# Windowed-attention score matmuls: head-to-slot placement in the two-bank PSUM score tile and the issue order of high and low products

A Trainium2 kernel in Tile, reviewed for correctness before it was run.

## The reference

~~~python
import math
import jax, jax.numpy as jnp
from jax import lax
import numpy as np
D_MODEL = 1024
BATCH = 1
SEQ = 4096
DEPTH = 1
DEC_BATCH = 8
DEC_SEQ = 1
PAST_LEN = 4096
PAGE_SIZE = 128
D_MIX = D_MODEL
D_RNN = D_MIX // 2
N_RNN_BLOCKS = 8
RNN_BLOCK = D_RNN // N_RNN_BLOCKS
CONV_W = 4
LRU_C = 8.0
D_ATT = D_MIX - D_RNN
HEAD_DIM = 64
N_HEADS = D_ATT // HEAD_DIM
N_KV_HEADS = 2
GROUP = N_HEADS // N_KV_HEADS
KV_DIM = N_KV_HEADS * HEAD_DIM
WINDOW = 128
N_BUCKETS = 32
MAX_DISTANCE = 128
EPS = 1e-6
NEG_INF = -1e30
SPLITS = (D_RNN, 2 * D_RNN, 2 * D_RNN + D_ATT, 2 * D_RNN + D_ATT + KV_DIM, 2 * D_RNN + D_ATT + 2 * KV_DIM)
D_IN = 2 * D_RNN + 2 * D_ATT + 2 * KV_DIM
kernel_name = 'hymba_rglru_swa_sink_decode_step'
def rms_norm(x, g):
    xf = x.astype(jnp.float32)
    y = xf * lax.rsqrt(jnp.mean(xf * xf, axis=-1, keepdims=True) + EPS)
    return (y * g.astype(jnp.float32)).astype(x.dtype)
def t5_bucket(dist):
    dist = jnp.maximum(dist, 0)
    max_exact = N_BUCKETS // 2
    d = jnp.maximum(dist, 1).astype(jnp.float32)
    large = max_exact + (jnp.log(d / max_exact) / math.log(MAX_DISTANCE / max_exact)
                         * (N_BUCKETS - max_exact)).astype(jnp.int32)
    large = jnp.minimum(large, N_BUCKETS - 1)
    return jnp.where(dist < max_exact, dist, large)
def rel_bias_from_dist(dist, rel_bias):
    b = rel_bias.astype(jnp.float32)[t5_bucket(dist)]
    return jnp.moveaxis(b, -1, 0).reshape(N_KV_HEADS, GROUP, *dist.shape)
def softmax_with_sink(s, sinks):
    sk = jnp.broadcast_to(sinks.astype(jnp.float32).reshape(N_KV_HEADS, GROUP, 1, 1), s.shape[:-1] + (1,))
    p = jax.nn.softmax(jnp.concatenate([s, sk], axis=-1), axis=-1)
    return p[..., :-1]
def window_attention_prompt(q, k, v, sinks, rel_bias):
    B, S = q.shape[:2]
    nb = S // WINDOW
    qb = q.astype(jnp.float32).reshape(B, nb, WINDOW, N_KV_HEADS, GROUP, HEAD_DIM) * (HEAD_DIM ** -0.5)
    pad = jnp.zeros((B, WINDOW, N_KV_HEADS, HEAD_DIM), jnp.float32)
    kp = jnp.concatenate([pad, k.astype(jnp.float32)], axis=1).reshape(B, nb + 1, WINDOW, N_KV_HEADS, HEAD_DIM)
    vp = jnp.concatenate([pad, v.astype(jnp.float32)], axis=1).reshape(B, nb + 1, WINDOW, N_KV_HEADS, HEAD_DIM)
    kb = jnp.concatenate([kp[:, :-1], kp[:, 1:]], axis=2)
    vb = jnp.concatenate([vp[:, :-1], vp[:, 1:]], axis=2)
    qi = jnp.arange(WINDOW)[:, None]
    kj = jnp.arange(2 * WINDOW)[None, :]
    dist = qi + WINDOW - kj
    band = (dist >= 0) & (dist < WINDOW)
    has_prev = (jnp.arange(nb)[:, None, None] > 0) | (kj >= WINDOW)[None]
    mask = band[None] & has_prev
    bias = rel_bias_from_dist(dist, rel_bias)
    s = jnp.einsum('bnqhgd,bnkhd->bnhgqk', qb, kb) + bias[None, None]
    s = jnp.where(mask[None, :, None, None], s, NEG_INF)
    p = softmax_with_sink(s, sinks)
    o = jnp.einsum('bnhgqk,bnkhd->bnqhgd', p, vb)
    return o.reshape(B, S, D_ATT)
def window_attention_sample(q, k, v, k_buf, v_buf, sinks, rel_bias):
    B, T = q.shape[:2]
    wb = k_buf.shape[1]
    kc = jnp.concatenate([k_buf.astype(k.dtype), k], axis=1)
    vc = jnp.concatenate([v_buf.astype(v.dtype), v], axis=1)
    qf = q.astype(jnp.float32).reshape(B, T, N_KV_HEADS, GROUP, HEAD_DIM) * (HEAD_DIM ** -0.5)
    qi = jnp.arange(T)[:, None]
    kj = jnp.arange(wb + T)[None, :]
    dist = qi + wb - kj
    mask = (dist >= 0) & (dist < WINDOW)
    bias = rel_bias_from_dist(dist, rel_bias)
    s = jnp.einsum('bqhgd,bkhd->bhgqk', qf, kc.astype(jnp.float32)) + bias[None]
    s = jnp.where(mask[None, None, None], s, NEG_INF)
    p = softmax_with_sink(s, sinks)
    o = jnp.einsum('bhgqk,bkhd->bqhgd', p, vc.astype(jnp.float32))
    return o.reshape(B, T, D_ATT), kc[:, T:], vc[:, T:]
def causal_conv(x, conv_state, w, b):
    T = x.shape[1]
    xp = jnp.concatenate([conv_state.astype(x.dtype), x], axis=1)
    y = b.astype(x.dtype) + w[0].astype(x.dtype) * xp[:, 0:T]
    for tap in range(1, CONV_W):
        y = y + w[tap].astype(x.dtype) * xp[:, tap:tap + T]
    return y, xp[:, T:]
def rg_lru(x, h0, w_a, b_a, w_x, b_x, lam):
    B, T, _ = x.shape
    xf = x.astype(jnp.float32)
    xb = xf.reshape(B, T, N_RNN_BLOCKS, RNN_BLOCK)
    r = jax.nn.sigmoid(jnp.einsum('btni,nij->btnj', xb, w_a.astype(jnp.float32)).reshape(B, T, D_RNN)
                       + b_a.astype(jnp.float32))
    i = jax.nn.sigmoid(jnp.einsum('btni,nij->btnj', xb, w_x.astype(jnp.float32)).reshape(B, T, D_RNN)
                       + b_x.astype(jnp.float32))
    log_a = -LRU_C * r * jax.nn.softplus(-lam.astype(jnp.float32))
    a = jnp.exp(log_a)
    bx = jnp.sqrt(-jnp.expm1(2.0 * log_a)) * (i * xf)
    def combine(left, right):
        a1, b1 = left
        a2, b2 = right
        return a1 * a2, a2 * b1 + b2
    a_cum, b_cum = lax.associative_scan(combine, (a, bx), axis=1)
    h = a_cum * h0.astype(jnp.float32)[:, None] + b_cum
    return h, h[:, -1]
def decoder_layer(x, conv_state, h0, k_buf, v_buf, win_buf, rel_bias,
                  norm_pre, norm_post, w_in, conv_w, conv_b, w_gate_a, b_gate_a,
                  w_gate_x, b_gate_x, lru_lambda, attn_sinks, w_out):
    B, T, _ = x.shape
    xn = rms_norm(x, norm_pre)
    proj = jnp.einsum('btd,de->bte', xn, w_in.astype(xn.dtype))
    x_rnn, g_rnn, q, k, v, g_att = jnp.split(proj, SPLITS, axis=-1)
    xc, new_conv = causal_conv(x_rnn, conv_state, conv_w, conv_b)
    h, h_last = rg_lru(xc, h0, w_gate_a, b_gate_a, w_gate_x, b_gate_x, lru_lambda)
    rnn_out = h * jax.nn.silu(g_rnn.astype(jnp.float32))
    q = q.reshape(B, T, N_HEADS, HEAD_DIM)
    k = k.reshape(B, T, N_KV_HEADS, HEAD_DIM)
    v = v.reshape(B, T, N_KV_HEADS, HEAD_DIM)
    if k_buf is None:
        att = window_attention_prompt(q, k, v, attn_sinks, rel_bias)
        new_k, new_v = k[:, T - win_buf:], v[:, T - win_buf:]
    else:
        att, new_k, new_v = window_attention_sample(q, k, v, k_buf, v_buf, attn_sinks, rel_bias)
    att_out = att * jax.nn.silu(g_att.astype(jnp.float32))
    mix = jnp.concatenate([rnn_out, att_out], axis=-1).astype(x.dtype)
    out = jnp.einsum('bte,ed->btd', mix, w_out.astype(x.dtype))
    y = x + rms_norm(out, norm_post)
    return y, new_conv, h_last, new_k, new_v
def setup_inputs(seed: int = 0) -> dict:
    key = jax.random.key(seed)
    ks = jax.random.split(key, 20)
    win_buf = min(WINDOW, PAST_LEN)
    nrm = jax.random.normal
    x_prompt = nrm(ks[0], (BATCH, SEQ, D_MODEL), jnp.float32)
    x_sample = nrm(ks[1], (DEC_BATCH, DEC_SEQ, D_MODEL), jnp.float32)
    state_conv = nrm(ks[2], (DEPTH, DEC_BATCH, CONV_W - 1, D_RNN), jnp.float32)
    state_rnn = 0.5 * nrm(ks[3], (DEPTH, DEC_BATCH, D_RNN), jnp.float32)
    cache_k_win = nrm(ks[4], (DEPTH, DEC_BATCH, win_buf, N_KV_HEADS, HEAD_DIM), jnp.float32)
    cache_v_win = nrm(ks[5], (DEPTH, DEC_BATCH, win_buf, N_KV_HEADS, HEAD_DIM), jnp.float32)
    norm_pre = 1.0 + 0.05 * nrm(ks[6], (DEPTH, D_MODEL), jnp.float32)
    norm_post = 1.0 + 0.05 * nrm(ks[7], (DEPTH, D_MODEL), jnp.float32)
    w_in = nrm(ks[8], (DEPTH, D_MODEL, D_IN), jnp.float32) * D_MODEL ** -0.5
    conv_w = nrm(ks[9], (DEPTH, CONV_W, D_RNN), jnp.float32) * CONV_W ** -0.5
    conv_b = 0.01 * nrm(ks[10], (DEPTH, D_RNN), jnp.float32)
    w_gate_a = nrm(ks[11], (DEPTH, N_RNN_BLOCKS, RNN_BLOCK, RNN_BLOCK), jnp.float32) * RNN_BLOCK ** -0.5
    b_gate_a = 0.01 * nrm(ks[12], (DEPTH, D_RNN), jnp.float32)
    w_gate_x = nrm(ks[13], (DEPTH, N_RNN_BLOCKS, RNN_BLOCK, RNN_BLOCK), jnp.float32) * RNN_BLOCK ** -0.5
    b_gate_x = 0.01 * nrm(ks[14], (DEPTH, D_RNN), jnp.float32)
    a0 = jax.random.uniform(ks[15], (DEPTH, D_RNN), jnp.float32, minval=0.9, maxval=0.999)
    s = a0 ** (1.0 / LRU_C)
    lru_lambda = jnp.log(s) - jnp.log1p(-s)
    attn_sinks = 0.5 * nrm(ks[16], (DEPTH, N_HEADS), jnp.float32)
    rel_bias = 0.1 * nrm(ks[17], (N_BUCKETS, N_HEADS), jnp.float32)
    w_out = nrm(ks[18], (DEPTH, D_MIX, D_MODEL), jnp.float32) * D_MIX ** -0.5
    return {'x_prompt': x_prompt, 'x_sample': x_sample, 'state_conv': state_conv, 'state_rnn': state_rnn,
            'cache_k_win': cache_k_win, 'cache_v_win': cache_v_win,
            'norm_pre': norm_pre, 'norm_post': norm_post, 'w_in': w_in, 'conv_w': conv_w, 'conv_b': conv_b,
            'w_gate_a': w_gate_a, 'b_gate_a': b_gate_a, 'w_gate_x': w_gate_x, 'b_gate_x': b_gate_x,
            'lru_lambda': lru_lambda, 'attn_sinks': attn_sinks, 'rel_bias': rel_bias, 'w_out': w_out}
def reference(x_prompt, x_sample, state_conv, state_rnn, cache_k_win, cache_v_win,
              norm_pre, norm_post, w_in, conv_w, conv_b, w_gate_a, b_gate_a, w_gate_x, b_gate_x,
              lru_lambda, attn_sinks, rel_bias, w_out):
    win_buf = cache_k_win.shape[2]
    y_prompt, y_sample = x_prompt, x_sample
    conv_p, rnn_p, kw_p, vw_p = [], [], [], []
    conv_s, rnn_s, kw_s, vw_s = [], [], [], []
    for l in range(DEPTH):
        lw = (norm_pre[l], norm_post[l], w_in[l], conv_w[l], conv_b[l], w_gate_a[l], b_gate_a[l],
              w_gate_x[l], b_gate_x[l], lru_lambda[l], attn_sinks[l], w_out[l])
        zc = jnp.zeros((y_prompt.shape[0], CONV_W - 1, D_RNN), y_prompt.dtype)
        zh = jnp.zeros((y_prompt.shape[0], D_RNN), jnp.float32)
        y_prompt, c, h, kw, vw = decoder_layer(y_prompt, zc, zh, None, None, win_buf, rel_bias, *lw)
        conv_p.append(c)
        rnn_p.append(h)
        kw_p.append(kw)
        vw_p.append(vw)
        y_sample, c, h, kw, vw = decoder_layer(y_sample, state_conv[l], state_rnn[l], cache_k_win[l],
                                               cache_v_win[l], win_buf, rel_bias, *lw)
        conv_s.append(c)
        rnn_s.append(h)
        kw_s.append(kw)
        vw_s.append(vw)
    new_conv_prompt = jnp.stack(conv_p)
    new_rnn_prompt = jnp.stack(rnn_p)
    new_k_win_prompt = jnp.stack(kw_p)
    new_v_win_prompt = jnp.stack(vw_p)
    new_conv_sample = jnp.stack(conv_s)
    new_rnn_sample = jnp.stack(rnn_s)
    new_k_win_sample = jnp.stack(kw_s)
    new_v_win_sample = jnp.stack(vw_s)
    return (y_prompt, y_sample, new_conv_prompt, new_rnn_prompt, new_k_win_prompt, new_v_win_prompt,
            new_conv_sample, new_rnn_sample, new_k_win_sample, new_v_win_sample)
_drawn_inputs = setup_inputs
def setup_inputs(seed=0):
    import zlib
    import numpy as np
    out = dict(_drawn_inputs(seed))
    spreads = {}
    factors = {'b_gate_a': 8.0, 'b_gate_x': 8.0, 'attn_sinks': 8.0, 'rel_bias': 3.755}
    for name, (base, spread) in spreads.items():
        noise = np.random.default_rng([zlib.crc32(name.encode()), seed]).standard_normal(out[name].shape)
        drawn = base * np.exp(spread * noise) if base else spread * noise
        out[name] = __import__('jax').numpy.asarray(drawn.astype(out[name].dtype))
    for name, factor in factors.items():
        out[name] = (out[name] * factor).astype(out[name].dtype)
    return out
~~~

## The kernel before

This version failed with a data race:

~~~text
PsumBankConflict: PSUM bank conflict (core 0): PE WRITE(S_0_0_0_5844) and the earlier PE WRITE(S_0_0_0_5844) both use PSUM bank 1, partitions 0-31, and nothing orders them: the earlier instruction is PE instruction #2760 and engine PE is only synchronized with PE instructions through #2748. PSUM collision: two Tensor Engine matmuls from different row tiles (stationary operands at SBUF partitions 64 and 0, tiling mode 64x128) write the same PSUM bank quadrant (partitions 0-127 and 0-127) without ordering. The PE array runs different row tiles of one tiling mode concurrently; on trn2 this is NRT error 1004 (PSUM_COLLISION) at 4 or more fp32 columns per matmul and silently wrong sums at 1-2 columns. Order the two with a semaphore wait, or put them on different banks. (neuron-cc's scheduler fences such pairs, in a pass concourse does not run; Tile serializes the accesses to each PSUM bank.)
Prior Instruction I-5850 :  PE Matmult out=[dt.float32@S_0_0_0_5844_set+896:[[1024, 128], [1, 128]]] in=[dt.float32r@kt_0_5779_set+131712:[[2048, 64], [1, 128]], dt.float32r@sq_0_1_5838_set+49536:[[768, 64], [1, 128]]] start_tensor_calc=False stop_tensor_calc=True tile_size=(64, 128) tile_position=(64, 0) 
[cut]
~~~

Parts that the change does not touch are left out, as marked.

~~~python
import math
from contextlib import ExitStack
import concourse.bass as bass
import concourse.tile as tile
from concourse import mybir
from concourse.masks import make_identity
from concourse._compat import with_exitstack
F32 = mybir.dt.float32
F32R = mybir.dt.float32r
U8 = mybir.dt.uint8
AF = mybir.ActivationFunctionType
ALU = mybir.AluOpType
P = 128
D = 1024
KD = D // P
DR = 512
HD = 64
NH = 8
EPS = 1e-6
BIG = 1e30
NSAMP = 8
SEQ = 4096
STEP = 384
A_ORDER = "P1 L P0 P2 R1 X0 R0 P3 X1 R2 X2 R3 S X3".split()
B_FIRST = "V Q0 K Q1 U00 U01 Q2 Q3 G0 U02 U10 G1 U11 U12 M00 M01 G2 G3 M02 X M10 M11 M12".split()
B_ORDER = "Q0 Q1 K Q2 V U00 U01 Q3 U02 U10 G0 U11 G2 G1 M00 M01 M02 U12 G3 M10 M11 M12 X".split()
# ... lines 27 to 31 left out
def hymba_kernel(ctx: ExitStack, tc: tile.TileContext, ins, outs):
# ... lines 33 to 43 left out
    NCH = len(chunks)
    act = nc.scalar.activation
    const = ctx.enter_context(tc.tile_pool(name="const", bufs=1))
    wpool = ctx.enter_context(tc.tile_pool(name="wpool", bufs=8))
    xpool = ctx.enter_context(tc.tile_pool(name="xpool", bufs=12))
    stage = ctx.enter_context(tc.tile_pool(name="stage", bufs=2))
    dram = ctx.enter_context(tc.tile_pool(name="dram", bufs=1, space=bass.MemoryType.DRAM))
    pcms = [tc.tile_pool(name=n, bufs=1, space=bass.MemoryType.PSUM) for n in ("psa0", "psa1", "psa2")]
    ps = [c.__enter__() for c in pcms]
    def ps_mm(n):
        if phase[0] == "A":
            return ps[0].tile([P, 512], F32, tag="mm", name=n, bufs=4)
        return ps[2].tile([P, 512], F32, tag="mm", name=n, bufs=2)
    def ps_s(n):
        if phase[0] == "A":
            return ps[1].tile([P, 1024], F32, tag="s", name=n, bufs=1)
        return ps[0].tile([P, 1024], F32, tag="s", name=n, bufs=2)
    def ps_t(n):
        if phase[0] == "A":
            return ps[2].tile([P, 512], F32, tag="t", name=n, bufs=2)
        return ps[1].tile([P, 512], F32, tag="t", name=n, bufs=1)
    def ps_v(n):
        if phase[0] == "A":
            return ps_t(n)
        return ps[1].tile([P, 512], F32, tag="v", name=n, bufs=1)
    phase = ["A"]
    xT_d = [dram.tile([P, 2, KD, n + s], F32, name=f"xT_d{i}") for i, (_, n, s) in enumerate(chunks)]
    mix_d = [dram.tile([P, KD, n + s], F32, name=f"mix_d{i}") for i, (_, n, s) in enumerate(chunks)]
    rb_d = dram.tile([NH, 256], F32, name="rb_d")
    ident = const.tile([P, P], F32, name="ident")
    make_identity(nc, ident)
    def load_w(src, n, pool, bufs=None, spare=None, eng=nc.vector, fast=False):
        ws = (spare or stage).tile([P, KD, P], F32, tag="ws", name=f"ws_{n}")
        nc.sync.dma_start(ws, src)
        wh = pool.tile([P, KD, P], F32R, tag="wh", name=f"wh_{n}", bufs=bufs)
        wl = pool.tile([P, KD, P], F32R, tag="wl", name=f"wl_{n}", bufs=bufs)
# ... lines 80 to 84 left out
        return wh, wl
    def load_w_in(m, pool=None, bufs=None, spare=None, eng=nc.vector, fast=False):
        return load_w(w_in_v[:, :, m * P:(m + 1) * P], f"in{m}", pool or wpool, bufs, spare, eng, fast)
    def load_w_out(e):
        return load_w(w_out_v[:, e, :].rearrange("p (k c) -> p k c", c=P), f"out{e}", wpool, eng=nc.gpsimd)
    def mm3(out, wh, wl, xh, xl, first, last):
        nc.tensor.matmul(out, wh, xh, start=first, stop=False)
        nc.tensor.matmul(out, wh, xl, start=False, stop=False)
# ... lines 93 to 98 left out
    mhalf = const.tile([P, 1], F32, name="mhalf")
# ... lines 100 to 103 left out
    def root(pool, ss, rows, n):
        rs = pool.tile([P, 1], F32, tag="rs", name=f"rs_{n}", bufs=4)
        nc.gpsimd.tensor_tensor(rs[:rows], ss[:rows], mhalf[:rows], op=ALU.pow)
        return rs
    def load_A(pool, ci):
# ... lines 109 to 113 left out
        for j, (src, rows, off) in enumerate(tiles):
            xs = pool.tile([P, D], F32, tag="xs", name=f"xs_{ci}_{j}", bufs=4)
            nc.sync.dma_start(xs[:rows], src)
            ss = pool.tile([P, 1], F32, tag="ss", name=f"ss_{ci}_{j}", bufs=4)
            if ci == 0 and j == 1:
                sq = pal.tile([P, D], F32, tag="uu", name=f"sq_{ci}_{j}", bufs=1)
                nc.vector.tensor_tensor_reduce(sq[:rows], xs[:rows], xs[:rows], op0=ALU.mult, op1=ALU.add,
                                               scale=1.0 / D, scalar=0.0, accum_out=ss[:rows])
            else:
                sq = pool.tile([P, D], mybir.dt.bfloat16, tag="sq", name=f"sq_{ci}_{j}", bufs=1)
# ... lines 124 to 131 left out
    def prep_A(ci, xn, ks, out):
        t0, npt, ns = chunks[ci]
        W = npt + ns
        for k in ks:
# ... lines 136 to 138 left out
            h = xpool.tile([P, STEP], F32R, tag="xh", name=f"xh_{ci}_{k}")[:, :W]
            l = xpool.tile([P, STEP], F32R, tag="xl", name=f"xl_{ci}_{k}")[:, :W]
# ... lines 141 to 145 left out
    def split_x(src, W, n, on_act=False, half=False):
        h = xpool.tile([P, STEP], F32R, tag="xh", name=f"xh_{n}")
        l = xpool.tile([P, STEP], F32R, tag="xl", name=f"xl_{n}")
        if on_act:
            act(h[:, :W], src, AF.Copy, scale=0.5 if half else 1.0)
        else:
            nc.vector.tensor_copy(h[:, :W], src)
        if half:
            nc.vector.scalar_tensor_tensor(l[:, :W], src, 0.5, h[:, :W], op0=ALU.mult, op1=ALU.subtract)
        else:
            nc.vector.tensor_sub(l[:, :W], src, h[:, :W])
        return h[:, :W], l[:, :W]
    cms = [tc.tile_pool(name=n, bufs=1) for n in ("pa_late", "pa", "prep")]
    pal, pa, prep = [c.__enter__() for c in cms]
    xn = load_A(prep, 0)
    def project2(w1, w2, xs, W, n, wait=False):
        p1, p2 = ps_mm(n + "_1"), ps_mm(n + "_2")
        if wait:
            for low in (False, True):
                for k in range(KD):
                    for pm, w in ((p1, w1), (p2, w2)):
                        if low:
                            nc.tensor.matmul(pm[:, :W], w[1][:, k, :], xs[0][k], start=False, stop=k == KD - 1)
                        else:
                            nc.tensor.matmul(pm[:, :W], w[0][:, k, :], xs[0][k], start=k == 0, stop=False)
                            nc.tensor.matmul(pm[:, :W], w[0][:, k, :], xs[1][k], start=False, stop=False)
            return p1, p2
        for k in range(KD):
# ... lines 174 to 176 left out
    grow = stage.tile([KD, P], F32, tag="xf", name="grow", bufs=4)
    nc.sync.dma_start(grow, norm_pre.rearrange("o (k p) -> (o k) p", p=P))
    cp0 = ps_t("cp0")
    nc.tensor.transpose(cp0[:, 0:KD], grow, ident[:KD, :KD])
    gpre = const.tile([P, KD], F32, name="gpre")
    nc.vector.tensor_copy(gpre, cp0[:, 0:KD])
    AORDER = [m for item in A_ORDER if item[0] == "P" for m in (int(item[1]), 4 + int(item[1]))]
    wA = {m: load_w_in(m, eng=nc.gpsimd, fast=True) for m in AORDER[:2]}
    xA = ([], [])
    prep_A(0, xn, range(KD), xA)
    crow = stage.tile([32, P], F32, tag="xf", name="crow", bufs=4)
# ... lines 188 to 192 left out
    cp = ps_t("cp")
    nc.tensor.transpose(cp[:, 0:32], crow, ident[:32, :32])
    cT = const.tile([P, 32], F32, name="cT")
    nc.vector.tensor_copy(cT, cp[:, 0:32])
# ... lines 197 to 199 left out
    hba = const.tile([P, 4], F32, name="hba")
    hbx = const.tile([P, 4], F32, name="hbx")
    nc.vector.tensor_scalar(hba, cT[:, 20:24], 0.5, None, op0=ALU.mult)
    nc.vector.tensor_scalar(hbx, cT[:, 24:28], 0.5, None, op0=ALU.mult)
    sp2 = const.tile([P, 4], F32, name="sp2")
    sp4n = const.tile([P, 4], F32, name="sp4n")
    spt = prep.tile([P, 20, 4], F32, name="spt")
# ... lines 207 to 213 left out
    z = spp.pop()
    nc.vector.tensor_scalar(z, u, 2.0, None, op0=ALU.add)
    rz = spp.pop()
    nc.vector.reciprocal(rz, z)
# ... lines 218 to 223 left out
    for j, c in enumerate((13.0, 11.0, 9.0, 7.0, 5.0, 3.0)):
        qn = spp.pop()
        nc.vector.scalar_tensor_tensor(qn, q, 1.0 / c, z2, op0=ALU.add, op1=ALU.mult)
        q = qn
    at = spp.pop()
    nc.vector.scalar_tensor_tensor(at, q, 1.0, zz, op0=ALU.add, op1=ALU.mult)
    rl = spp.pop()
    nc.vector.tensor_scalar(rl, nl, 0.0, None, op0=ALU.max)
    sp = spp.pop()
    nc.vector.scalar_tensor_tensor(sp, at, 2.0, rl, op0=ALU.mult, op1=ALU.add)
    nc.vector.tensor_scalar(sp2, sp, 2.0, None, op0=ALU.mult)
    nc.vector.tensor_scalar(sp4n, sp, -4.0, None, op0=ALU.mult)
# ... lines 236 to 238 left out
    def proj_A(pool, ci, c, ws, xs):
        t0, npt, ns = chunks[ci]
        W = npt + ns
        pm, pmg = project2(ws[c], ws[4 + c], xs, W, f"pr_{ci}_{c}", ci == 0 and c == AORDER[0])
        xr = pool.tile([P, STEP + 4], F32, tag="xr", name=f"xr_{ci}_{c}", bufs=3)
        if ci:
            nc.gpsimd.tensor_copy(xr[:, 0:3], xrprev[c])
        else:
            nc.gpsimd.memset(xr[:, 0:3], 0.0)
        act(xr[:, 3:3 + W], pm[:, :W], AF.Copy)
        xrprev[c] = const.tile([P, 3], F32, tag=f"xh{c}", name=f"xh_{ci}_{c}", bufs=2)
        nc.gpsimd.tensor_copy(xrprev[c], xr[:, npt:npt + 3])
        xc = pal.tile([P, STEP], F32, tag="xc", name=f"xc_{ci}_{c}", bufs=3)
        act(xc[:, :W], pm[:, :W], AF.Identity, scale=cw[:, 3, c:c + 1], bias=cb[:, c:c + 1])
        for t in range(3):
            nc.vector.scalar_tensor_tensor(xc[:, :npt], xr[:, t:t + npt], cw[:, t, c:c + 1], xc[:, :npt],
                                           op0=ALU.mult, op1=ALU.add)
        if ns:
            o = xc[:, npt:W]
            for t in range(3):
                nc.vector.scalar_tensor_tensor(o, scT[:, c, t, :], cw[:, t, c:c + 1], o, op0=ALU.mult, op1=ALU.add)
            nc.gpsimd.tensor_copy(xrs[:, c, :], xr[:, 3 + npt:3 + W])
        xk = pool.tile([P, 2, STEP], F32R, tag="xk", name=f"xk_{ci}_{c}", bufs=2)
# ... lines 262 to 264 left out
        th = pool.tile([P, STEP], F32, tag="thg", name=f"thg_{ci}_{c}", bufs=3)
        act(th[:, :W], pm[:, :W], AF.Tanh, scale=0.5)
        sg = pal.tile([P, STEP], F32, tag="sg", name=f"sg_{ci}_{c}", bufs=5)
        nc.vector.scalar_tensor_tensor(sg[:, :W], th[:, :W], 1.0, pm[:, :W], op0=ALU.add, op1=ALU.mult)
        return xc, xk, sg
    def rnn_A(pool, ci, c, uu, xc, xk, sg):
        t0, npt, ns = chunks[ci]
        W = npt + ns
        pg = ps_s(f"gt_{ci}_{c}")
        for g in range(2):
            o = pg[:, g * 512:g * 512 + W]
            mm3(o, gwh[:, 2 * c + g, :], gwl[:, 2 * c + g, :], xk[:, 0, :W], xk[:, 1, :W], True, True)
        def wt(tag, bufs=2, pool=pool):
            return pool.tile([P, STEP], F32, tag=tag, name=f"{tag}_{ci}_{c}", bufs=bufs)[:, :W]
        thr, thi = wt("thr", 3, pal), wt("thi", 4, pal)
        act(thr, pg[:, 0:W], AF.Tanh, scale=0.5, bias=hba[:, c:c + 1])
        act(thi, pg[:, 512:512 + W], AF.Tanh, scale=0.5, bias=hbx[:, c:c + 1])
        tt, aa = wt("tt", 2, pal), wt("aa", 4, pal)
        act(tt, thr, AF.Tanh, scale=sp2[:, c:c + 1], bias=sp2[:, c:c + 1])
        act(thr, thr, AF.Exp, scale=sp4n[:, c:c + 1], bias=sp4n[:, c:c + 1])
        nc.vector.scalar_tensor_tensor(thr, thr, 1.0, tt, op0=ALU.add, op1=ALU.mult)
        nc.gpsimd.tensor_scalar(aa, thr, -1.0, 1.0, op0=ALU.mult, op1=ALU.add)
        nc.vector.scalar_tensor_tensor(uu[:, c, :W], thr, 2.0, thr, op0=ALU.subtract, op1=ALU.mult)
        nc.vector.scalar_tensor_tensor(thi, thi, 1.0, xc[:, :W], op0=ALU.add, op1=ALU.mult)
        return aa, thi, sg
    def scan_A(pool, ci, uu, parts):
        t0, npt, ns = chunks[ci]
        W = npt + ns
        act(uu[:, :, :W], uu[:, :, :W], AF.Sqrt, scale=-0.25)
        for c, (aa, ix, sg) in enumerate(parts):
            nc.gpsimd.tensor_mul(ix, ix, uu[:, c, :W])
            hh = pal.tile([P, STEP], F32, tag="hh", name=f"hh_{ci}_{c}", bufs=4)
            nc.vector.tensor_tensor_scan(hh[:, :npt], aa[:, :npt], ix[:, :npt], hprev[c] if ci else 0.0,
                                         op0=ALU.mult, op1=ALU.add)
            hprev[c] = const.tile([P, 1], F32, tag=f"hl{c}", name=f"hl_{ci}_{c}", bufs=2)
            nc.gpsimd.tensor_copy(hprev[c], hh[:, npt - 1:npt])
# ... lines 301 to 307 left out
    xrs = const.tile([P, 4, NSAMP], F32, name="xrs")
    hs = const.tile([P, 4, NSAMP], F32, name="hs")
    scT = const.tile([P, 4, 3, NSAMP], F32, name="scT")
    h0T = const.tile([P, 4, NSAMP], F32, name="h0T")
    qz = const.tile([P, NSAMP, NH], F32, name="qz")
    ksT = const.tile([P, NSAMP], F32, name="ksT")
    vsT = const.tile([P, NSAMP], F32, name="vsT")
    sgS = const.tile([P, 4, NSAMP], F32, name="sgS")
    bneg = const.tile([P, NH, 130], F32, name="bneg")
    msk = const.tile([P, P], U8, name="msk")
    big = const.tile([P, 1], F32, name="big")
    bs = const.tile([NH, P], F32, name="bs")
    sk8 = const.tile([NH, 1], F32, name="sk8")
    def setup_bias(pool):
        oh = pool.tile([32, 256], F32, tag="misc", name="oh", bufs=1)
        nc.sync.dma_start(oh, onehot)
        rb = pool.tile([32, NH], F32, name="rb")
        nc.sync.dma_start(rb, rel_bias)
        nc.sync.dma_start(sk8, sinks.rearrange("o h -> h o"))
        pr = ps_t("pr_bias")
        nc.tensor.matmul(pr[:NH, 0:256], rb, oh, start=True, stop=True)
        rn = pool.tile([NH, 256], F32, tag="misc", name="rn", bufs=1)
        nc.vector.tensor_scalar(rn, pr[:NH, 0:256], -1.0, None, op0=ALU.mult)
# ... lines 331 to 333 left out
        rev = stage.tile([P, NH, P], F32, tag="ws", name="rev")
        nc.sync.dma_start(rev, bass.AP(tensor=r0.tensor, offset=r0.offset, ap=[[1, P], [256, NH], [1, P]]))
        anti = pool.tile([P, P], F32, tag="misc", name="anti", bufs=1)
        nc.gpsimd.memset(anti, 1.0)
        nc.gpsimd.affine_select(anti, anti, pattern=[[1, P]], compare_op=ALU.is_equal, fill=0.0, base=1 - P,
                                channel_multiplier=1)
        for half in range(2):
            pr2 = ps_t(f"pr_rev{half}")
            nc.tensor.matmul(pr2, anti, rev[:, 4 * half:4 * half + 4, :].rearrange("p h k -> p (h k)"),
                             start=True, stop=True)
            nc.vector.tensor_copy(bneg[:, 4 * half:4 * half + 4, 0:P], pr2.rearrange("p (h k) -> p h k", k=P))
        skb = pool.tile([P, NH], F32, name="skb")
        nc.sync.dma_start(skb, sinks.broadcast_to([P, NH]))
        nc.vector.tensor_scalar(bneg[:, :, P:P + 1], skb.rearrange("p (h o) -> p h o", o=1), -1.0, None, op0=ALU.mult)
        upper = pool.tile([P, P], F32, tag="misc", name="upper", bufs=1)
        nc.gpsimd.memset(upper, 1.0)
# ... lines 350 to 355 left out
    gwh = pa.tile([P, 8, P], F32R, name="gwh")
    gwl = pa.tile([P, 8, P], F32R, name="gwl")
    for i, m in enumerate(AORDER[2:], 2):
        wA[m] = load_w_in(m, spare=prep if i % 3 == 2 else None)
    gwf = pal.tile([P, 8, P], F32, tag="uu", name="gwf", bufs=1)
    nc.gpsimd.memset(gwf, 0.0)
# ... lines 362 to 367 left out
    scr = pa.tile([32, DR], F32, tag="misc", name="scr", bufs=1)
# ... lines 369 to 371 left out
    for c in range(4):
        nc.tensor.transpose(sps[:, c * 32:(c + 1) * 32], scr[:, c * P:(c + 1) * P], ident[:32, :32])
    spv = sps[:, 0:128].rearrange("p (c f) -> p c f", f=32)
    for c in range(4):
# ... lines 376 to 379 left out
    for ci in range(NCH):
        for item in A_ORDER:
# ... lines 382 to 385 left out
            elif f == "R":
                if "uu" not in s:
                    s["uu"] = pal.tile([P, 4, STEP], F32, tag="uu", name=f"uu_{ci}", bufs=1)
# ... lines 389 to 391 left out
            elif ci + 1 < NCH:
                if f == "L":
                    s["n"] = load_A(prep, ci + 1)
                else:
                    x = st[ci + 1].setdefault("x", ([], []))
                    prep_A(ci + 1, s["n"], (2 * c, 2 * c + 1), x)
# ... lines 398 to 401 left out
    def put_rows(views, rows, dst, n):
        pt = ps_t(f"pr_{n}")
        for c, v in enumerate(views):
            nc.tensor.transpose(pt[:rows, c * P:(c + 1) * P], v, ident)
        sb = stage.tile([P, 512], F32, tag="ws", name=f"rows_{n}")
        nc.vector.tensor_copy(sb[:rows], pt[:rows])
        nc.sync.dma_start(dst, sb[:rows])
    def put_states():
# ... lines 410 to 413 left out
        nc.sync.dma_start(o_convs[0, :, 0:2, :], st_conv[0, :, 1:3, :])
    def split_k(src, W, out, kv):
        r = slice(kv * HD, (kv + 1) * HD)
        for d in (lo, hi):
            act(out[d, kv, 0, P:P + W], src[r, :W], AF.Copy, scale=-0.125)
        for d in (lo, hi):
            nc.vector.scalar_tensor_tensor(out[d, kv, 1, P:P + W], src[r, :W], -0.125, out[r, kv, 0, P:P + W],
                                           op0=ALU.mult, op1=ALU.subtract)
    def load_x(ci):
        t0, npt, ns = chunks[ci]
        W = npt + ns
        out = ([], [])
        for k in range(KD):
            for i, tag in enumerate(("xh", "xl")):
                t = xpool.tile([P, STEP], F32R, tag=tag, name=f"{tag}_B{ci}_{k}")[:, :W]
# ... lines 429 to 431 left out
    def prep_B(ci, src, on_act, half=()):
        t0, npt, ns = chunks[ci]
        W = npt + ns
        xh, xl = [], []
        for k in range(KD):
            xf = stage.tile([P, STEP], F32, tag="xf", name=f"xf_{src.name}_{k}", bufs=4)
# ... lines 438 to 443 left out
    def chunk_B(ci, st, before):
        t0, npt, ns = chunks[ci]
        W = npt + ns
        nb = npt // P
        last = ci == NCH - 1
        def key():
            kt = pb.tile([P, 2, 2, P + STEP], F32R, tag="kt", name=f"kt_{ci}", bufs=2)
# ... lines 451 to 455 left out
            pm = project(wB[12], st["xs"], W, f"pk_{ci}")
            for kv in range(2):
                split_k(pm, npt, kt, kv)
            if ns:
                nc.vector.tensor_copy(ksT, pm[:, npt:W])
            if last:
                kl = pbl.tile([P, 2 * P], F32, tag="sh", name="kl", bufs=2)[:, :P]
                act(kl, pm[:, npt - P:npt], AF.Copy)
                pt = ps_t("pt_kl")
                nc.tensor.transpose(pt[:, 0:P], kl, ident)
                kr = pbl.tile([P, 2 * P], F32, tag="sh", name="kr", bufs=2)[:, :P]
                nc.vector.tensor_copy(kr, pt[:, 0:P])
                nc.sync.dma_start(o_kp.rearrange("o b j v d -> (o b j) (v d)"), kr)
        def value():
            pm = project(wB[13], st["xs"], W, f"pv_{ci}")
            vt = pb1.tile([P, STEP], F32, tag="vt", name=f"vt_{ci}", bufs=1)
# ... lines 472 to 475 left out
            for b in range(nb):
                nc.tensor.transpose(pv[:, b * P:(b + 1) * P], vt[:, b * P:(b + 1) * P], ident)
            st["vs"] = vs = [pb.tile([P, 2, 2, HD], F32R, tag="vs", name=f"vs_{ci}_{b}", bufs=6) for b in range(nb)]
            pvv = pv[:, 0:nb * P].rearrange("p (b v d) -> p b v d", v=2, d=HD)
# ... lines 480 to 483 left out
            if last:
                vr = pbl.tile([P, 2 * P], F32, tag="sh", name="vr", bufs=2)[:, :P]
                act(vr, pv[:, (nb - 1) * P:nb * P], AF.Copy)
                nc.sync.dma_start(o_vp.rearrange("o b j v d -> (o b j) (v d)"), vr)
        def query(c):
            pm = project(wB[8 + c], st["xs"], W, f"pq_{ci}_{c}")
            sq = pb1.tile([P, 2, STEP], F32R, tag="sq", name=f"sq_{ci}_{c}", bufs=4)
            act(sq[lo, 0, :npt], pm[lo, :npt], AF.Copy)
            act(sq[hi, 1, :npt], pm[hi, :npt], AF.Copy)
            nc.vector.tensor_sub(sq[hi, 0, :npt], pm[lo, :npt], sq[lo, 0, :npt])
            nc.vector.tensor_sub(sq[lo, 1, :npt], pm[hi, :npt], sq[hi, 1, :npt])
            if ns:
                kv = c // 2
                for par in range(2):
                    act(qz[kv * HD:(kv + 1) * HD, :, 2 * c + par], pm[par * HD:(par + 1) * HD, npt:W], AF.Copy,
                        scale=0.125)
            st["q", c] = sq
        def gate(c):
            pm = project(wB[14 + c], st["xs"], W, f"pga_{ci}_{c}")
            th = pbl.tile([P, STEP], F32, tag="thb", name=f"thb_{ci}_{c}", bufs=1)
            act(th[:, :W], pm[:, :W], AF.Tanh, scale=0.5)
            if c % 2 == 0:
                st["sg", c // 2] = pbl.tile([P, 2, STEP], F32, tag="sgb", name=f"sgb_{ci}_{c}", bufs=3)
            sg = st["sg", c // 2]
            nc.vector.scalar_tensor_tensor(sg[:, c % 2, :W], th[:, :W], 1.0, pm[:, :W], op0=ALU.add, op1=ALU.mult)
            if ns:
                nc.vector.tensor_copy(sgS[:, c], sg[:, c % 2, npt:W])
        def unit(kv, b):
            if b >= nb:
                return
            if b == 0:
                st["mx", kv] = pbl.tile([P, 2, STEP], F32, tag="mxb", name=f"mxb_{ci}_{kv}", bufs=2)
            kt, vs, mx = st["kt"], st["vs"], st["mx", kv]
            vprev = before["vs"][-1] if ci else None
            n = f"{ci}_{kv}_{b}"
            first = ci == 0 and b == 0
            S = ps_s(f"S_{n}").rearrange("p (h k) -> p h k", h=4)
            kr = slice(P, 2 * P) if first else slice(b * P, b * P + 2 * P)
            def score(g, low):
                c, par = kv * 2 + g // 2, g % 2
                r = ((lo, hi)[par]) if low else slice(0, P)
                nc.tensor.matmul(S[:, g, P:2 * P] if first else S[:, g, :],
                                 st["q", c][r, par, b * P:(b + 1) * P], kt[r, kv, int(low), kr],
                                 start=not low, stop=low, skip_group_check=True)
            for g, low in ((0, False), (2, False), (1, False), (3, False), (0, True), (3, True), (2, True), (1, True)):
                score(g, low)
            if not first:
                vp = vs[b - 1][:, kv] if b else vprev[:, kv]
                vx = pbl.tile([P, 3, 2, HD], F32R, tag="vx", name=f"vx_{n}", bufs=2)
                act(vx[lo, 0], vs[b][lo, kv], AF.Copy)
                act(vx[hi, 0], vp[hi], AF.Copy)
                for r in (lo, hi):
                    act(vx[r, 1], vp[lo], AF.Copy)
                    act(vx[r, 2], vp[hi], AF.Copy)
            tt = pb.tile([P, 4, 130], F32, tag="tt", name=f"tt_{n}", bufs=3)
            nc.gpsimd.tensor_copy(tt[:, :, P:P + 1], bneg[:, 4 * kv:4 * kv + 4, P:P + 1])
            own = S[:, :, P:2 * P]
            mb = msk.rearrange("p (o k) -> p o k", o=1).broadcast_to([P, 4, P])
            if first:
                dat = big.rearrange("p (o k) -> p o k", o=1).broadcast_to([P, 4, P])
            else:
                dat = S[:, :, 0:P]
            nc.vector.copy_predicated(own, mb, dat)
            nm = pb.tile([P, 4], F32, tag="nm", name=f"nm_{n}", bufs=4)
            for g in range(4):
                nc.vector.tensor_tensor_reduce(tt[:, g, 0:P], own[:, g, :], bneg[:, kv * 4 + g, 0:P], op0=ALU.add,
                                               op1=ALU.min, scale=1.0, scalar=3.0e38, accum_out=nm[:, g:g + 1])
            nc.vector.tensor_tensor(nm, nm, bneg[:, 4 * kv:4 * kv + 4, P], op=ALU.min)
            sm = pb.tile([P, 4], F32, tag="sm", name=f"sm_{n}", bufs=4)
            for g in range(4):
                act(tt[:, g, 0:P + 1], tt[:, g, 0:P + 1], AF.Exp, scale=-1.0, bias=nm[:, g:g + 1],
                    accum_out=sm[:, g:g + 1])
            ri = pb.tile([P, 4], F32, tag="ri", name=f"ri_{n}", bufs=4)
            nc.vector.reciprocal(ri, sm)
            pp = tt[:, :, 0:P]
            nc.vector.tensor_mul(pp, pp, ri.rearrange("p (h o) -> p h o", o=1).broadcast_to([P, 4, P]))
            pt = ps_t(f"pT_{n}")
            for g in range(4):
                nc.tensor.transpose(pt[:, g * P:(g + 1) * P], pp[:, g, :], ident)
            ph = pbl.tile([P, 4, P], F32R, tag="ph", name=f"ph_{n}", bufs=2)
            pl = pbl.tile([P, 4, P], F32R, tag="pl", name=f"pl_{n}", bufs=1)
            phs, pls = ph.rearrange("p h k -> p (h k)"), pl.rearrange("p h k -> p (h k)")
            act(phs, pt, AF.Copy)
            nc.vector.tensor_sub(pls, pt, phs)
            po = ps_v(f"po_{n}")
            if first:
                for i, w in enumerate((ph, pl)):
                    nc.tensor.matmul(po, vs[b][:, kv].rearrange("p l d -> p (l d)"),
                                     w.rearrange("p h k -> p (h k)"), start=i == 0, stop=i == 1)
            else:
                p2 = pbl.tile([P, 4, P], F32R, tag="p2", name=f"p2_{n}", bufs=1)
                for src in (ph, pl):
                    for r, ro in ((lo, hi), (hi, lo)):
                        dst = p2[r if src is ph else ro, :, r]
                        nc.gpsimd.affine_select(dst, src[r, :, r], pattern=[[0, 4], [-1, HD]],
                                                compare_op=ALU.is_gt, fill=0.0, base=0, channel_multiplier=1)
                        nc.gpsimd.affine_select(src[r, :, r], src[r, :, r], pattern=[[0, 4], [1, HD]],
                                                compare_op=ALU.is_ge, fill=0.0, base=0, channel_multiplier=-1)
                pog = po.rearrange("p (h k) -> p h k", k=P)
                for r, vm, v2 in ((lo, vx[:, 0], vx[:, 1]), (hi, vs[b][:, kv], vx[:, 2])):
                    for i, (w, v) in enumerate(((ph, vm), (pl, vm), (p2, v2))):
                        nc.tensor.matmul(pog[:, :, r], v.rearrange("p l d -> p (l d)"), w[:, :, r],
                                         start=i == 0, stop=i == 2)
            pov = po.rearrange("p (c two k) -> p two c k", two=2, k=P)
            sh = pbl.tile([P, 2, P], F32, tag="sh", name=f"sh_{n}", bufs=2)
# ... lines 589 to 592 left out
            nc.vector.tensor_add(oo[hi], pov[hi, 1], sh[hi])
        def scale(kv, b):
            if b >= nb:
                return
            mx = st["mx", kv]
            oo = mx[:, :, b * P:(b + 1) * P]
            nc.gpsimd.tensor_mul(oo, oo, st["sg", kv][:, :, b * P:(b + 1) * P])
            if b == nb - 1:
                nc.sync.dma_start(mix_d[ci][:, 4 + 2 * kv:6 + 2 * kv, 0:npt], mx[:, :, 0:npt])
        return {"K": key, "V": value, "Q": query, "G": gate, "U": unit, "M": scale}
    def attend_sample(pool):
        def window(new, cache, dst, n):
            pr = ps_t(f"pr_{n}")
            nc.tensor.transpose(pr[:NSAMP, 0:P], new, ident)
            row = pbl.tile([NSAMP, P], F32, tag="sh", name=f"row_{n}", bufs=2)
            nc.vector.tensor_copy(row, pr[:NSAMP, 0:P])
            win = pbl.tile([P, NSAMP, P], F32, tag="wh", name=f"win_{n}", bufs=2)
# ... lines 610 to 616 left out
        kT = pbl.tile([P, NSAMP, P], F32, tag="wl", name="kT_s", bufs=2)
        for half in range(2):
            pt = ps_t(f"ptk_{half}")
            for b in range(4):
                nc.tensor.transpose(pt[:, b * P:(b + 1) * P], kw[:, half * 4 + b, :], ident)
            nc.vector.tensor_copy(kT[:, half * 4:half * 4 + 4].rearrange("p b k -> p (b k)"), pt)
        yield
        T = pbl.tile([P, NSAMP, P], F32, tag="wl", name="T_s", bufs=2)[:NH]
        for half, f in enumerate((ps_t, ps_v)):
            S = f(f"S_samp{half}")[:NH].rearrange("p (b k) -> p b k", k=P)
            for b in range(4):
                nc.tensor.matmul(S[:, b, :], qz[:, half * 4 + b, :], kT[:, half * 4 + b, :], start=True, stop=True)
            nc.vector.tensor_tensor(T[:, half * 4:half * 4 + 4], S,
                                    bs.rearrange("p (o k) -> p o k", o=1).broadcast_to([NH, 4, P]), op=ALU.add)
        m = pool.tile([NH, 4, NSAMP], F32, name="m_s")
        nc.vector.tensor_reduce(m[:, 0], T, axis=mybir.AxisListType.X, op=ALU.max)
        nc.vector.tensor_scalar(m[:, 1], m[:, 0], sk8, None, op0=ALU.max)
        nc.vector.tensor_sub(T, T, m[:, 1].rearrange("p (b o) -> p b o", o=1).broadcast_to([NH, NSAMP, P]))
        act(T, T, AF.Exp)
        nc.vector.tensor_reduce(m[:, 2], T, axis=mybir.AxisListType.X, op=ALU.add)
        act(m[:, 3], m[:, 1], AF.Exp, scale=-1.0, bias=sk8)
        nc.vector.tensor_add(m[:, 2], m[:, 2], m[:, 3])
# ... lines 639 to 642 left out
        for b in range(NSAMP):
            nc.tensor.transpose(pt[:, b * NH:(b + 1) * NH], T[:, b, :], ident[:NH, :NH])
        PT = pool.tile([P, NSAMP, NH], F32, name="PT_s")
        nc.vector.tensor_copy(PT.rearrange("p b h -> p (b h)"), pt[:, 0:NSAMP * NH])
        yield
        po = ps_v("po_s")
        for b in range(NSAMP):
            nc.tensor.matmul(po[:, b * NH:(b + 1) * NH], vw[:, b, :], PT[:, b, :], start=True, stop=True)
        pov = po[:, 0:NSAMP * NH].rearrange("p (b c two) -> p two c b", c=4, two=2)
        at = pool.tile([P, 4, NSAMP], F32, name="at_s")
        for par in range(2):
            for kv in range(2):
                act(at[par * HD:(par + 1) * HD, 2 * kv:2 * kv + 2, :],
                    pov[kv * HD:(kv + 1) * HD, par, 2 * kv:2 * kv + 2, :], AF.Copy)
        nc.vector.scalar_tensor_tensor(at, at, 0.5, sgS, op0=ALU.mult, op1=ALU.mult)
        n = chunks[-1][1]
# ... lines 659 to 662 left out
    pcms = [tc.tile_pool(name=n, bufs=1, space=bass.MemoryType.PSUM) for n in ("psb0", "psb1", "psb2")]
    ps[:] = [c.__enter__() for c in pcms]
    cms = [tc.tile_pool(name=n, bufs=1) for n in ("pb_late", "pb", "pb1")]
    pbl, pb, pb1 = [c.__enter__() for c in cms]
    xB = load_x(0)
    for item in B_FIRST:
        if item[0] in "KVQG":
            m = {"K": 12, "V": 13, "Q": 8, "G": 14}[item[0]] + (int(item[1]) if item[0] in "QG" else 0)
            wB[m] = load_w_in(m, eng=nc.gpsimd) if len(wB) < 8 else load_w_in(m, pbl, 2, eng=nc.gpsimd)
    state = [{} for _ in chunks]
    state[0]["xs"] = xB
    work = [chunk_B(ci, state[ci], state[ci - 1]) for ci in range(NCH)]
    for ci in range(NCH):
        for item in B_ORDER if ci else B_FIRST:
            f, args = item[0], [int(i) for i in item[1:]]
            if f == "X":
                if ci + 1 < NCH:
                    state[ci + 1]["xs"] = load_x(ci + 1)
            else:
                work[ci][f](*args)
        if ci == 1:
            put_states()
    gpost = pb.tile([P, D], F32, tag="kt", name="gpost", bufs=2)
# ... lines 686 to 689 left out
    for ci in range(NCH):
        t0, npt, ns = chunks[ci]
        mh, ml = prep_B(ci, mix_d[ci], True, range(4))
        tiles = [(x_p[t0 + i * P:t0 + (i + 1) * P, :], y_p[t0 + i * P:t0 + (i + 1) * P, :], P, i * P)
                 for i in range(npt // P)]
        if ns:
            both = pbl.tile([P, 8, 40], F32R, tag="thb", name="both", bufs=1)
            zero = pbl.tile([P, 8, 24], F32, tag="sh", name="zero", bufs=2)
# ... lines 698 to 703 left out
        for j, (xsrc, ydst, rows, off) in enumerate(tiles):
            n = f"{ci}_{j}"
            final = ci == NCH - 1 and j == len(tiles) - 1
            xr = stage.tile([P, D], F32, tag="ws", name=f"xr2_{n}")[:rows]
            nc.sync.dma_start(xr, xsrc)
            if final:
                cuts = [(0, 512), (512, 768), (768, D)]
                po = [f(f"out_{n}_{i}") for i, f in enumerate((ps_mm, ps_t, ps_v))]
            else:
                cuts = [(0, 512), (512, D)]
                if turn % 3 == 0:
                    po = [ps_mm(f"out_{n}_{i}") for i in range(2)]
                else:
                    po = ps_s(f"out_{n}")
                    po = [po[:, 0:512], po[:, 512:D]]
                turn += 1
            po = [p[:, 0:c[1] - c[0]] for p, c in zip(po, cuts)]
            ss = const.tile([P, 3], F32, tag="ssc", name=f"ssc_{n}", bufs=4)
            def product(e, p, c):
                wh, wl = [w.rearrange("p k c -> p (k c)")[:, c[0]:c[1]] for w in wC[e]]
                st, sp = e == 0, e == 7
                if rows < P:
                    nc.tensor.matmul(p[:40], both[:, e, :], wh, start=st, stop=False)
                    nc.tensor.matmul(p[:40], both[:, e, :], wl, start=False, stop=sp)
                    return
                a, b = mh[e][:, off:off + rows], ml[e][:, off:off + rows]
                nc.tensor.matmul(p, a, wh, start=st, stop=False)
                nc.tensor.matmul(p, a, wl, start=False, stop=False)
                nc.tensor.matmul(p, b, wh, start=False, stop=sp)
            if final:
                for p, c in zip(po, cuts):
                    for e in range(8):
                        product(e, p, c)
            else:
                for e in range(8):
                    for p, c in zip(po, cuts):
                        product(e, p, c)
            if rows < P:
                for i, p in enumerate(po):
                    low = pbl.tile([NSAMP, 512], F32, tag="sgb", name=f"low_{i}", bufs=3)
                    act(low, p[32:40], AF.Copy)
                    nc.vector.tensor_add(p[:rows], p[:rows], low)
            for i, (p, c) in enumerate(zip(po, cuts)):
                sq = stage.tile([P, 512], mybir.dt.bfloat16, tag="sqc", name=f"sqc_{n}_{i}", bufs=1)
                act(sq[:rows, :c[1] - c[0]], p[:rows], AF.Square, scale=1.0 / 32.0, accum_out=ss[:rows, i:i + 1])
                if final and i:
                    po[i] = stage.tile([P, STEP], F32, tag="xf", name=f"pg_{i}", bufs=4)[:, 0:c[1] - c[0]]
                nc.vector.tensor_mul(po[i][:rows], p[:rows], gpost[:rows, c[0]:c[1]])
            nc.vector.tensor_scalar(ss[:rows, 0:1], ss[:rows, 0:1], ss[:rows, 1:2], EPS, op0=ALU.add, op1=ALU.add)
            if final:
                nc.vector.tensor_add(ss[:rows, 0:1], ss[:rows, 0:1], ss[:rows, 2:3])
            rs = root(const, ss[:, 0:1], rows, f"c{n}")
            for p, c in zip(po, cuts):
                o = xr[:, c[0]:c[1]]
                nc.vector.scalar_tensor_tensor(o, p[:rows], rs[:rows], o, op0=ALU.mult, op1=ALU.add)
                if final:
                    nc.sync.dma_start(ydst[:, c[0]:c[1]], o)
# ... lines 761 to 768 left out
_INS = ['x_prompt', 'x_sample', 'state_conv', 'state_rnn', 'cache_k_win', 'cache_v_win', 'norm_pre', 'norm_post',
        'w_in', 'conv_w', 'conv_b', 'w_gate_a', 'b_gate_a', 'w_gate_x', 'b_gate_x', 'lru_lambda', 'attn_sinks',
        'rel_bias', 'w_out']
_OUTS = [((1, 4096, 1024), 'float32'), ((8, 1, 1024), 'float32'), ((1, 1, 3, 512), 'float32'), ((1, 1, 512), 'float32'),
# ... lines 773 to 782 left out
def build(nc, arrays):
    args = []
    for name in _INS + ['onehot']:
        a = arrays[f"in_{name}_dram"]
        args.append(nc.dram_tensor(f"in_{name}_dram", a.shape, mybir.dt.from_np(a.dtype), kind="ExternalInput").ap())
    res = []
    for i, (shape, dtype) in enumerate(_OUTS):
        res.append(nc.dram_tensor(f"out_{i}_dram", shape, F32, kind="ExternalOutput").ap())
    with tile.TileContext(nc, schedule_with_timeline_sim=True) as tc:
        hymba_kernel(tc, args, res)
def kernel(**inputs):
    import numpy as np
    import concourse.bacc as bacc
    from concourse.bass_utils import run_bass_kernel_spmd
    nc = bacc.Bacc("TRN2", target_bir_lowering=False, num_devices=1, dynamic_dma_scratch_size=1024)
    arrays = {f"in_{name}_dram": np.ascontiguousarray(inputs[name]) for name in _INS}
    arrays["in_onehot_dram"] = _bucket_table()
# ... lines 800 to 803 left out
~~~

## The change

The change keeps the low-product score matmuls of the two 64-row tiles in separate PSUM banks. Heads are mapped to score slots by `slots = (0, 2, 1, 3)`, so even heads, whose low product reads partitions 0-63, use the first bank and odd heads, whose low product reads partitions 64-127, use the second. All four full-height products are issued first and the four half-height ones after them, so consecutive low products alternate row tiles and banks and can overlap in the PE array. The bias-and-minimum step reads each head back through the same map.

~~~diff
--- before.py
+++ after.py
@@ -521,13 +521,16 @@
             kr = slice(P, 2 * P) if first else slice(b * P, b * P + 2 * P)
             def score(g, low):
                 c, par = kv * 2 + g // 2, g % 2
                 r = ((lo, hi)[par]) if low else slice(0, P)
-                nc.tensor.matmul(S[:, g, P:2 * P] if first else S[:, g, :],
+                slot = slots[g]
+                nc.tensor.matmul(S[:, slot, P:2 * P] if first else S[:, slot, :],
                                  st["q", c][r, par, b * P:(b + 1) * P], kt[r, kv, int(low), kr],
                                  start=not low, stop=low, skip_group_check=True)
-            for g, low in ((0, False), (2, False), (1, False), (3, False), (0, True), (3, True), (2, True), (1, True)):
-                score(g, low)
+            slots = (0, 2, 1, 3)
+            for low in (False, True):
+                for g in range(4):
+                    score(g, low)
             if not first:
                 vp = vs[b - 1][:, kv] if b else vprev[:, kv]
                 vx = pbl.tile([P, 3, 2, HD], F32R, tag="vx", name=f"vx_{n}", bufs=2)
                 act(vx[lo, 0], vs[b][lo, kv], AF.Copy)
@@ -545,9 +548,9 @@
                 dat = S[:, :, 0:P]
             nc.vector.copy_predicated(own, mb, dat)
             nm = pb.tile([P, 4], F32, tag="nm", name=f"nm_{n}", bufs=4)
             for g in range(4):
-                nc.vector.tensor_tensor_reduce(tt[:, g, 0:P], own[:, g, :], bneg[:, kv * 4 + g, 0:P], op0=ALU.add,
+                nc.vector.tensor_tensor_reduce(tt[:, g, 0:P], own[:, slots[g], :], bneg[:, kv * 4 + g, 0:P], op0=ALU.add,
                                                op1=ALU.min, scale=1.0, scalar=3.0e38, accum_out=nm[:, g:g + 1])
             nc.vector.tensor_tensor(nm, nm, bneg[:, 4 * kv:4 * kv + 4, P], op=ALU.min)
             sm = pb.tile([P, 4], F32, tag="sm", name=f"sm_{n}", bufs=4)
             for g in range(4):
~~~

## The check

The check is the build for the chip, then a run in the instruction-level simulator with its race detector on. The run must end, and the outputs must be finite and agree with the reference within bounds. The ways it can end:

A. it passes
B. a data race: two accesses to the same memory (SBUF, PSUM or DRAM) that nothing orders, a PSUM bank conflict among them
C. a semaphore race: a wait that different increments can meet, or an increment or clear that is not ordered with a wait and can change what the wait sees
D. deadlock or hang: instructions wait on each other for ever, whether the build finds the cycle, the simulator stops, or the run times out
E. NaN or inf turns up in an output or on the way
F. wrong values: finite, but they differ from the reference by more than the check allows
G. a read of memory that was never written or still holds another tile's data, or an access out of bounds
H. the build refuses the kernel: no space, an operand or instruction that the hardware rules do not allow, or a check of the builder such as low-precision accumulation
I. the chip stops the program with an error

## The review, before the run

**Geometry.** `S` is `[P, 1024]` F32, which is two 2 KiB banks, viewed as four slots of 256 columns. Slots 0 and 1 lie in bank 0, and slots 2 and 3 in bank 1. With `slots = (0, 2, 1, 3)`, g=0 and g=2 go to bank 0, and g=1 and g=3 to bank 1.

**The reported row-tile conflict.** In the old order low g=3 (partitions 64-127, slot 3) was followed by low g=2 (partitions 0-63, slot 2), both in bank 1. Now `par = g % 2` selects both row tile and bank. Bank 0 gets low products only from row tile 0, and bank 1 only from row tile 64. The high products use all 128 rows, which is another tiling mode. The old run already passed high-to-low pairs in one bank before it stopped. This conflict is closed.

**Reuse of S.** `ps_s` has `bufs=2` in phase B. A slot returns only after the Vector reads of `own` and `dat`, which Tile orders against the next writer.

**Reader mapping.** `copy_predicated` treats all four slots alike, so the permutation does not matter there. `tensor_tensor_reduce` reads `own[:, slots[g], :]` with `bneg[:, kv * 4 + g, 0:P]` and writes `tt[:, g]`. Everything after it is in head order. `slots` is assigned before `score` is called, so the closure is valid.

**Operands.** The high product contracts the stacked q-high and q-residual rows with duplicated k-high. The low product is q-high times the k-residual on the matching half. Slices and shapes agree, including the 128-column case under `first`.

**Accumulation flags: the least trusted place.** The call has `start=not low, stop=low, skip_group_check=True`. All four high products therefore carry `start=True`, and all are issued before any low product. The Trainium skill's "PSUM — Partial Sum Buffer" says a starting matmul clears the written-bits of the whole 2 KiB bank on the quadrants it touches, not only of its own columns. A later matmul without start then overwrites wherever the bit is clear.

Trace of bank 0:
1. High g=0 starts, writes slot 0 and sets its bits.
2. High g=2 starts, clears the bits of the whole bank, writes slot 1 and sets only slot 1's bits.
3. Low g=0 has start=False. Slot 0's bits are clear, so it overwrites the high product.
4. Low g=2 finds slot 1's bits set and adds correctly.

Bank 1 behaves the same way: high g=3 clears the bits of high g=1, and low g=1 overwrites slot 2. Tile keeps same-bank accesses in program order, so scheduling cannot rescue this. `skip_group_check=True` turns off the check that might have objected.

In every unit, g=0 and g=1 are left with only q-high times the k-residual, which is close to zero. That affects heads 0, 1, 4 and 5. Their softmax then sees little beyond bias and sink. Values stay finite, because the scores are small and the minimum still bounds the exponent. The real scores have a spread of order one, so the attention output of half the heads is materially wrong. It reaches `y_prompt` through the output projection and the post-norm. A kernel that splits operands into high and low parts for near-fp32 accuracy will not hide that.

The old order had the same defect (g=0 then g=1 in bank 0), but the race stopped the run first. A safe form would finish each head's pair before the next start in that bank, or set start only on the first high product per bank.

**Other groups.** `pog` finishes its lo group before its hi group starts. `rnn_A` puts its two gates in separate banks. `project2` and `product` use one group per bank. The sample scores are single start-and-stop matmuls.

**Space, semaphores, uninitialised reads.** No allocation changed. Under `first`, only columns P:2P of each slot are written and read.

Chances: A 0.11, B 0.06, C 0.01, D 0.01, E 0.02, F 0.75, G 0.02, H 0.02, I 0.00.

Forecast: F

## The result

The version gave wrong values.

~~~text
output 0 (1, 4096, 1024): relative error 7.964e-02 (under 2e-2 is asked for); farthest at (0, 3, 488): -0.28805088996887207 for 1.3272422552108765
output 1 (8, 1, 1024): relative error 7.132e-07 (under 2e-2 is asked for); farthest at (3, 0, 957): -0.3509330749511719 for -0.3509378433227539
output 2 (1, 1, 3, 512): relative error 6.188e-07 (under 2e-2 is asked for); farthest at (0, 0, 2, 69): 0.7068694233894348 for 0.7068729996681213
output 3 (1, 1, 512): relative error 2.131e-06 (under 2e-2 is asked for); farthest at (0, 0, 283): 2.399489164352417 for 2.3994736671447754
output 4 (1, 1, 128, 2, 64): relative error 6.404e-07 (under 2e-2 is asked for); farthest at (0, 0, 110, 1, 31): 2.6965813636779785 for 2.696587324142456
output 5 (1, 1, 128, 2, 64): relative error 6.359e-07 (under 2e-2 is asked for); farthest at (0, 0, 56, 1, 7): -2.4113166332244873 for -2.4113218784332275
output 6 (1, 8, 3, 512): relative error 2.767e-07 (under 2e-2 is asked for); farthest at (0, 1, 2, 183): -2.6341493129730225 for -2.634146213531494
output 7 (1, 8, 512): relative error 4.227e-07 (under 2e-2 is asked for); farthest at (0, 5, 428): -0.2322833240032196 for -0.23228082060813904
output 8 (1, 8, 128, 2, 64): relative error 4.284e-08 (under 2e-2 is asked for); farthest at (0, 5, 127, 0, 45): -0.5591248273849487 for -0.5591273307800293
output 9 (1, 8, 128, 2, 64): relative error 4.433e-08 (under 2e-2 is asked for); farthest at (0, 7, 127, 0, 49): -2.896280288696289 for -2.896277904510498
~~~

## The repair

A later version passed the same check. Against the failing version:

~~~diff
--- before.py
+++ after.py
@@ -519,19 +519,19 @@
             first = ci == 0 and b == 0
             S = ps_s(f"S_{n}").rearrange("p (h k) -> p h k", h=4)
             kr = slice(P, 2 * P) if first else slice(b * P, b * P + 2 * P)
             def score(g, low):
                 c, par = kv * 2 + g // 2, g % 2
                 r = ((lo, hi)[par]) if low else slice(0, P)
                 slot = slots[g]
                 nc.tensor.matmul(S[:, slot, P:2 * P] if first else S[:, slot, :],
                                  st["q", c][r, par, b * P:(b + 1) * P], kt[r, kv, int(low), kr],
-                                 start=not low, stop=low, skip_group_check=True)
+                                 start=not low and g < 2, stop=low, skip_group_check=True)
             slots = (0, 2, 1, 3)
             for low in (False, True):
                 for g in range(4):
                     score(g, low)
             if not first:
                 vp = vs[b - 1][:, kv] if b else vprev[:, kv]
                 vx = pbl.tile([P, 3, 2, HD], F32R, tag="vx", name=f"vx_{n}", bufs=2)
                 act(vx[lo, 0], vs[b][lo, kv], AF.Copy)
                 act(vx[hi, 0], vp[hi], AF.Copy)
~~~

## Why

**The fault.** `S` has 1024 F32 columns per partition, which is two 2 KiB banks of 512 columns. The view `h=4` makes four slots of 256 columns, two per bank. With `slots = (0, 2, 1, 3)`, heads g=0 and g=2 share the first bank, and g=1 and g=3 share the second.

Each head is an accumulation of two matmuls, a high and a low product, with `start=not low`. The loop `for low in (False, True):` issues all four high products first, so two groups are open in each bank at once and both set start. The Trainium skill's "PSUM — Partial Sum Buffer" states that a starting matmul clears the written-bits of its whole bank on the quadrants it writes. It leaves the data alone. A later matmul without start adds where the bit is set and overwrites where it is clear.

In the first bank the order of events is:

1. High g=0 starts, writes slot 0 and sets the bits of slot 0.
2. High g=2 starts, clears the bits of the whole bank, writes slot 1 and sets only the bits of slot 1.
3. Low g=0 has no start. Slot 0's bits are clear, so it overwrites the high product.
4. Low g=2 finds slot 1's bits set and adds.

The second bank does the same with g=1 (slot 2, lost) and g=3 (slot 3, correct). For each `kv`, heads `kv * 4` and `kv * 4 + 1` lose their main score, which means heads 0, 1, 4 and 5. What remains is q-high times the k-residual, close to zero. Their softmax is then set almost entirely by bias, mask and sink, so the values stay finite.

**The message.** Only output 0, `y_prompt`, is off, at 7.964e-02 against 2e-2. Every other output is near 1e-6 or better. The recurrence states and the key and value windows do not pass through `S`. `y_sample` gets its scores in `attend_sample`, where each score matmul has `start=True, stop=True`. These results point to the prompt-only attention path, of which `unit` is the main part, and show no fault in the projections before it.

**The repair.** One expression changes: `start=not low and g < 2`. Now high g=0 is the only start in the first bank and high g=1 the only start in the second. Each clears its bank. High g=2 and g=3 then find clear bits on slots 1 and 3, so they overwrite stale data and set their own bits. The bits of all four slots are set when the low products arrive, and all four add. This is a cure, because the sums themselves become right. The repair depends on g < 2 naming the first head issued in each bank, which holds for this slot map and loop order.

`skip_group_check=True`, the slot map and the readback `own[:, slots[g], :]` are the same in the failing and the passing version, so none of them is wrong by itself.

**The earlier race.** The old message names an output at column 896, which is slot 3, own half: 3 × 256 + 128. The new map puts the two 64-row tiles in different banks, and the race is not reported again. By the same rule the old order would have lost g=0 and g=2, since high g=1 and high g=3 started in their banks before the lows. The race stopped that version before any output was compared, so this is not run.

**Not settled.** No contents of `S` and no per-head errors are printed. The list of affected heads is worked out from the code.

## On a chip

It would do the same harm on trn2, silently. The Trainium skill's "PSUM — Partial Sum Buffer" reports as measured that a second start in one bank and quadrant makes the first group's next matmul overwrite its partial sum, with no error raised; this kernel was not run on a chip in anything shown.

## The review in hindsight

The review was right. The step that decided it was the bit trace of one bank: "High g=2 starts, clears the bits of the whole bank, writes slot 1 and sets only slot 1's bits", followed by the overwrite by low g=0. It also predicted the affected output, `y_prompt`. One of its two suggested remedies, to "set start only on the first high product per bank", is the repair that passed.

It separated two questions about one bank. The row-tile conflict was closed by the new map, and the accumulation flags were not.

One step rests on more than the review quotes: "Tile keeps same-bank accesses in program order, so scheduling cannot rescue this" has the support of the earlier message, which says "Tile serializes the accesses to each PSUM bank", though the same message reports a pair of matmuls from different row tiles in one bank that nothing ordered. The wrong result agrees with the claim.

## What to carry to other kernels

When matmuls are regrouped or reordered within a PSUM tile, list for each bank which accumulation groups are open at once and which of their matmuls set start. A start clears the written-bits of the whole 2 KiB bank on the quadrants it writes, so check that no matmul carries it into a bank and quadrant where another group has begun and is unfinished, and that a group begun without start finds the bits of its columns clear or, on trn2, its columns set to 0.0 by a memset first. Removing a bank conflict says nothing about these flags: here the race was no longer reported and the output was wrong, with no error raised.
